# A change to a kernel

A Trainium2 kernel in raw Bass. Each change is traced through the code before it is run; then its result is given, and at the end why.

## The inputs

From the reference program:

~~~python
D_MODEL = 1024
BATCH = 1
SEQ = 256
DEPTH = 2
DEC_BATCH = 8
DEC_SEQ = 1
PAST_LEN = 1024
PAGE_SIZE = 128
N_HEADS = 8
N_KV_HEADS = 2
GROUP = N_HEADS // N_KV_HEADS
HEAD_DIM = 64
WINDOW = 128
ATTN_BLOCK = 128
ROPE_THETA = 10000.0
DN_HEADS = 4
DN_DK = 128
DN_DV = 128
CONV_W = 4
DN_CHUNK = 64
D_FF = 2816
EPS = 1e-6
ATTN_Q = N_HEADS * HEAD_DIM
ATTN_KV = N_KV_HEADS * HEAD_DIM
DN_QK = DN_HEADS * DN_DK
DN_V = DN_HEADS * DN_DV
CONV_DIM = 2 * DN_QK + DN_V
SPLIT_SIZES = (ATTN_Q, ATTN_KV, ATTN_KV, CONV_DIM, DN_V, DN_HEADS, DN_HEADS, D_MODEL, D_MODEL)
IN_COLS = sum(SPLIT_SIZES)
kernel_name = "hybrid_swa_sink_gated_deltanet_macaron_step"
_drawn_inputs = setup_inputs
def setup_inputs(seed: int = 0) -> dict:
    key = jax.random.key(seed)
    ks = jax.random.split(key, 24)
    nrm = jax.random.normal
    f32 = jnp.float32
    dt = jnp.exp(jax.random.uniform(ks[14], (DEPTH, DN_HEADS), minval=math.log(1e-3), maxval=math.log(1e-1)))
    return {
        "x_prompt": nrm(ks[0], (BATCH, SEQ, D_MODEL), f32),
        "x_sample": nrm(ks[1], (DEC_BATCH, DEC_SEQ, D_MODEL), f32),
        "cache_swa_k": nrm(ks[2], (DEPTH, DEC_BATCH, WINDOW, N_KV_HEADS, HEAD_DIM), f32),
        "cache_swa_v": nrm(ks[3], (DEPTH, DEC_BATCH, WINDOW, N_KV_HEADS, HEAD_DIM), f32),
        "state_dn": 0.05 * nrm(ks[4], (DEPTH, DEC_BATCH, DN_HEADS, DN_DK, DN_DV), f32),
        "state_conv": nrm(ks[5], (DEPTH, DEC_BATCH, CONV_W - 1, CONV_DIM), f32),
        "ffn1_norm": 1.0 + 0.02 * nrm(ks[6], (DEPTH, D_MODEL), f32),
        "ffn1_w_gate_up": nrm(ks[7], (DEPTH, D_MODEL, 2 * D_FF), f32) * D_MODEL ** -0.5,
        "ffn1_w_down": nrm(ks[8], (DEPTH, D_FF, D_MODEL), f32) * D_FF ** -0.5,
        "mix_norm": 1.0 + 0.02 * nrm(ks[9], (DEPTH, D_MODEL), f32),
        "w_in": nrm(ks[10], (DEPTH, D_MODEL, IN_COLS), f32) * D_MODEL ** -0.5,
        "q_norm": 1.0 + 0.02 * nrm(ks[11], (DEPTH, HEAD_DIM), f32),
        "k_norm": 1.0 + 0.02 * nrm(ks[12], (DEPTH, HEAD_DIM), f32),
        "attn_sinks": 0.5 * nrm(ks[13], (DEPTH, N_HEADS), f32),
        "conv_w": nrm(ks[15], (DEPTH, CONV_W, CONV_DIM), f32) * CONV_W ** -0.5,
        "dn_A_log": jnp.log(jax.random.uniform(ks[16], (DEPTH, DN_HEADS), minval=1.0, maxval=16.0)),
        "dn_dt_bias": dt + jnp.log(-jnp.expm1(-dt)),
        "dn_out_norm": 1.0 + 0.02 * nrm(ks[17], (DEPTH, DN_DV), f32),
        "w_attn_o": nrm(ks[18], (DEPTH, ATTN_Q, D_MODEL), f32) * ATTN_Q ** -0.5,
        "w_dn_o": nrm(ks[19], (DEPTH, DN_V, D_MODEL), f32) * DN_V ** -0.5,
        "w_out": nrm(ks[20], (DEPTH, D_MODEL, D_MODEL), f32) * D_MODEL ** -0.5,
        "ffn2_norm": 1.0 + 0.02 * nrm(ks[21], (DEPTH, D_MODEL), f32),
        "ffn2_w_gate_up": nrm(ks[22], (DEPTH, D_MODEL, 2 * D_FF), f32) * D_MODEL ** -0.5,
        "ffn2_w_down": nrm(ks[23], (DEPTH, D_FF, D_MODEL), f32) * D_FF ** -0.5,
    }
def setup_inputs(seed=0):
    import zlib
    import numpy as np
    out = dict(_drawn_inputs(seed))
    spreads = {}
    factors = {'ffn1_norm': 3.927,
     'q_norm': 31.858,
     'k_norm': 8.68,
     'attn_sinks': 56.016,
     'dn_out_norm': 28.328,
     'ffn2_norm': 5.007}
    for name, (base, spread) in spreads.items():
        noise = np.random.default_rng([zlib.crc32(name.encode()), seed]).standard_normal(out[name].shape)
        drawn = base * np.exp(spread * noise) if base else spread * noise
        out[name] = __import__('jax').numpy.asarray(drawn.astype(out[name].dtype))
    for name, factor in factors.items():
        out[name] = (out[name] * factor).astype(out[name].dtype)
    return out
~~~

## The kernel

This version passes the check below. Parts that the changes do not touch are left out, as marked.

~~~python
from contextlib import ExitStack
import numpy as np
import concourse.bass as bass
from concourse import mybir
F32 = mybir.dt.float32
F32R = mybir.dt.float32r
ACT = mybir.ActivationFunctionType
ALU = mybir.AluOpType
AX = mybir.AxisListType
P = 128
DEPTH, D_MODEL, D_FF = 2, 1024, 2816
T, B = 256, 8
N = T + B
PAST_LEN, WINDOW = 1024, 128
N_HEADS, N_KV, HEAD_DIM = 8, 2, 64
GROUP = N_HEADS // N_KV
H, DK, CONV_W = 4, 128, 4
# ... lines 18 to 56 left out
LEV_FIRST, DB = 4, 16
# ... lines 58 to 65 left out
    def __init__(self, sem, per_layer, before=0):
        self.sem, self.per_layer, self.before = sem, per_layer, before
    def at(self, layer, n):
        return layer * self.per_layer + (self.before + n)
class Steps:
    def __init__(self, sem, name, plan):
        self.sem, self.n = sem, 0
# ... lines 73 to 79 left out
    def at(self, layer, *name):
        return layer * max(self.seen.values(), default=1) + self.seen.get(name, 1)
def host_constants():
# ... lines 83 to 88 left out
    half = HEAD_DIM // 2
    for m in range(P):
        k = m + half if m % HEAD_DIM < half else m - half
        c[k, K_PERM + m] = -1.0 if m % HEAD_DIM < half else 1.0
        c[m, K_BLK2 + m // HEAD_DIM] = 1
    pos = np.concatenate([np.arange(T), np.full(B, PAST_LEN)]).astype(np.float32)
    inv = (1.0 / (np.float32(10000.0) ** (np.arange(half, dtype=np.float32) / half))).astype(np.float32)
    ang = pos[None] * inv[i % half][:, None]
# ... lines 97 to 101 left out
        at = K_LEV + 64 * (lv - LEV_FIRST)
# ... lines 103 to 151 left out
def host_params(a):
# ... lines 153 to 163 left out
    cw = a["conv_w"].reshape(DEPTH, CONV_W, 3, H, P)[:, :, [1, 0, 2]]
# ... lines 165 to 172 left out
def build(nc, stream, xT, params, consts, outs, ins, plan):
    ctx = ExitStack()
    with ctx:
# ... lines 176 to 207 left out
        def sig(name, per_layer, before=0):
            return Signal(ctx.enter_context(nc.semaphore(name)), per_layer, before)
        w_loaded = [ctx.enter_context(nc.semaphore(f"w_loaded{r}")) for r in range(RING)]
        w_head = sig("w_head", UNITS)
        w_tail = sig("w_tail", UNITS)
        w_used = sig("w_used", UNITS, 1)
# ... lines 214 to 223 left out
        par_ready = sig("par_ready", 1)
        x_done = sig("x_done", 24, 8)
        xh_done = sig("xh_done", 24, 8)
        xl_done = sig("xl_done", 24, 8)
        sq_done = sig("sq_done", 24, 8)
        acc_done = sig("acc_done", 24, 8)
        ss_ready = sig("ss_ready", 3)
        var_ready = sig("var_ready", 3)
        acc_clear = sig("acc_clear", 3, 1)
        rstd_ready = sig("rstd_ready", 3)
        rsb_ready = sig("rsb_ready", 3)
        rs_ready = sig("rs_ready", 3)
        gate_ready = sig("gate_ready", 2 * FT)
        glu_g = sig("glu_g", 2 * FT)
        glu_t = sig("glu_t", 2 * FT)
        glu_a = sig("glu_a", 2 * FT)
        glu_free = sig("glu_free", 2 * FT, RING)
        glu_h = sig("glu_h", 2 * FT)
        glu_hh = sig("glu_hh", 2 * FT)
        h_ready = sig("h_ready", 2 * FT, RING)
        out_ready = sig("out_ready", 12)
# ... lines 245 to 257 left out
        def split_half(L, u, half):
            mid = used_tiles(u) // 2
            if half:
# ... lines 261 to 293 left out
        def pe_spread(L, n):
            nc.tensor.wait_ge(rstd_ready.sem, rstd_ready.at(L, n + 1))
            for b in range(3):
                mm = nc.tensor.transpose(STAT[:, b * THIRD:(b + 1) * THIRD], rst[0:THIRD, b:b + 1].to_broadcast([THIRD, P]),
# ... lines 298 to 397 left out
        def hh_tile(f):
            return tile_of(hh, f) if isinstance(f, int) else hh[:, bass.ds(f * N, N)]
        def hl_tile(f):
            return tile_of(hl, f) if isinstance(f, int) else hl[:, bass.ds(f * N, N)]
# ... lines 402 to 454 left out
                    split_whole(L, u + 1, (u + 1) % RING)
        def act_down(L, ph):
            u0, e0 = (U_D1, U_D2)[ph], (0, 16)[ph]
            col = (C_MIX, C_N1NEXT)[ph]
            for m in range(KT):
                for u in {0: (0,), 1: (1, 2)}[m % 2]:
                    u += u0 + m // 2 * 3
                    split_head(L, u + AHEAD, (u + AHEAD) % RING, (u + AHEAD) // RING)
                act_operand(L, e0 + m, m, col)
        def steps(name):
            return Steps(ctx.enter_context(nc.semaphore(name)), name, plan)
        gt = place("gt", 16 * N, at=arena)
        z = place("z", H * N, at=arena + 16 * N)
        CW = T + 3 + B
        craw_at = arena + 20 * N
        craw = place("craw", 12 * CW, at=craw_at)
        cv_at = craw_at + -(-12 * CW // 8) * 8
        cv = place("cv", 12 * N, at=cv_at)
        top[0] = max(top[0], -(-(cv_at + 12 * N) // 8) * 8)
        mixh = place("mixh", KT * N, F32R, at=craw_at)
        assert KT * N <= 12 * CW
        mixl_v = place("mixl_v", 4 * N, F32R, at=cv_at + 8 * N)
        mixl_z = place("mixl_z", 4 * N, F32R, at=arena + 16 * N)
        act_scr, sq4, k_scr = gt[:, 0:4 * N], gt[:, 4 * N:8 * N], gt[:, 8 * N:9 * N]
        rope_a, rope_b, z_scr = gt[:, 9 * N:10 * N], gt[:, 10 * N:11 * N], gt[:, 11 * N:15 * N]
        crawv = place("crawv", 4 * CW, at=arena + 11 * N)
        assert 4 * CW <= 5 * N
        aq_at = top[0]
        aq = place("aq", 4 * N)
        oah = place("oah", 4 * N, F32R, at=aq_at)
        oal = place("oal", 4 * N, F32R, at=top[0])
        ak, av = place("ak", N), place("av", N)
        kT = place("kT", N)
        cst = place("cst", 12 * 3 * B)
        assert 3 * N + 12 * 3 * B >= 4 * N
        kc = place("kc", B * P)
        vc = place("vc", B * P)
        st_at = top[0] - 2 * B * P
        states = place("states", 2 * B * P, at=st_at)
        rows1 = place("rows1", 256, F32R, at=top[0])
        ktok, vtok = place("ktok", 3 * P), place("vtok", 3 * P)
        otok_at = top[0]
        otok = place("otok", 2 * 512)
        names = ("K", "T", "U", "Y", "B", "P")
        m0T_at = top[0] + 512
        M = [{n: place("m0" + n, 512) for n in names},
             {n: place("m1" + n, 512, at=craw_at + 512 * i) for i, n in enumerate(names)}]
        sm_at = top[0]
        smx = nc.alloc_sbuf_tensor_at("smx", [P, 4 * 384], F32, offset=base0 + 4 * gbuf_at)
        sm = [smx[:, 384 * i:384 * (i + 1)] for i in range(2)]
        ptb = [smx[:, 384 * (2 + i):384 * (3 + i)] for i in range(2)]
        drows = [place("drow0", B * P, F32R, at=craw_at), place("drow1", B * P, F32R, at=craw_at + 2 * 512),
                 place("drow2", B * P, F32R, at=gbuf_at), place("drow3", B * P, F32R, at=otok_at)]
        assert 2 * B * P <= 8 * N and 8 * N <= 5 * 512
# ... lines 509 to 516 stand in the diff
        ba8 = place("ba8", N)
        bt = place("bt", 24)
        small = place("small", 12 * 12)
        x2, ab, e1, lnv, sp_, g_, bet, th, negA, egx = [small[:, 12 * i:12 * (i + 1)] for i in range(10)]
        eg = place("eg", 24)
        kbs, hbs, rqg, btk = place("kbs", 8), place("hbs", 8), place("rqg", 8), place("btk", 8)
        dx, abc = place("dx", 64), place("abc", 64)
        pa_, pb_ = place("pa_", 96), place("pb_", 96)
        stp, sts = place("stp", 36), place("sts", 96)
        st, rkq = place("st", 80), place("rkq", 80)
        kq2, dgs = place("kq2", 64), place("dgs", 64)
        avar, arst = place("avar", 6), place("arst", 6)
        qvar, rqa = place("qvar", 16), place("rqa", 16)
        svar, srst = place("svar", 1), place("srst", 1)
        mx, nm, den, esk, rec = [place(n, 16) for n in ("mx", "nm", "den", "esk", "rec")]
        sT, sl, pts = place("sT", 64), place("sl", 130), place("pts", 64)
        rmat, pvs, oas = [place(n, 32) for n in ("rmat", "pvs", "oas")]
        prod, qsq = place("prod", 64), place("qsq", 64)
        smax, snm, sden, sesk, srec = [place(n, 1) for n in ("smax", "snm", "sden", "sesk", "srec")]
        oss, ovar, orst = place("oss", 8), place("ovar", 8), place("orst", 8)
        qkp, qkb, dlt, tmp32, osq, osv, osr = [place(n, 32) for n in ("qkp", "qkb", "dlt", "tmp32", "osq", "osv", "osr")]
        rows0 = place("rows0", 256, F32R, at=sq_at)
        kstk, dstk = place("kstk", 96, F32R), place("dstk", 96, F32R)
        assert base0 + 4 * top[0] <= nc.sbuf_usable_end, (top[0], nc.sbuf_usable_end)
        win_ready = sig("win_ready", 19)
        win_free = sig("win_free", 38, 2)
        pe_ba, pe_dn, pe_at, pe_sd = steps("pe_ba"), steps("pe_dn"), steps("pe_at"), steps("pe_sd")
        v_ba, v_conv, v_dn, v_at, v_sd = steps("v_ba"), steps("v_conv"), steps("v_dn"), steps("v_at"), steps("v_sd")
        a_ba, a_conv, a_dn, a_at, a_sd = steps("a_ba"), steps("a_conv"), steps("a_dn"), steps("a_at"), steps("a_sd")
        g_mix = steps("g_mix")
        v_gate, a_gate = steps("v_gate"), steps("a_gate")
        pe_ad, v_ad, a_ad = steps("pe_ad"), steps("v_ad"), steps("a_ad")
        d_cst, d_kc, d_vc = sig("d_cst", 16), sig("d_kc", 16), sig("d_vc", 16)
        d_state = [sig("d_state0", 16), sig("d_state1", 16)]
        d_stout = sig("d_stout", 64)
        d_conv = sig("d_conv", 32)
# ... lines 553 to 560 stand in the diff
        ident, ones = con[:, K_ID:K_ID + P], con[:, K_ONES:K_ONES + P]
        def turn(out, src):
            n = src.shape[0]
            if n == P and src.shape[1] == P:
                return TE.transpose(out, src, ident)
            return TE.matmul(out, src, con[0:n, K_ID:K_ID + n], start=True, stop=True)
        def mixl(m):
            return tile_of(mixl_v, m) if m < 4 else tile_of(mixl_z, m - 4)
        def hd4(t):
            return t.rearrange("p (h d) -> p h d", h=4)
        def hs(t, h):
            return t[:, h * P:(h + 1) * P]
        def cvt(group, h):
            n = {"q": 0, "k": 4, "v": 8}[group] + h
            return cv[:, n * N:(n + 1) * N]
        def craw1(i):
            return craw[:, i * CW:(i + 1) * CW] if i < 8 else crawv[:, (i - 8) * CW:(i - 7) * CW]
        def craw4(g):
            return (craw[:, 4 * g * CW:(4 * g + 4) * CW] if g < 2 else crawv[:, :]).rearrange("p (c w) -> p c w", c=4)
        def at_tile(i):
            return ORDER.index(i) + 1
        LAST_IN_CRAW = 1
        def cv4(group):
            n = {"q": 0, "k": 4, "v": 8}[group]
            return cv[:, n * N:(n + 4) * N].rearrange("p (h t) -> p h t", h=4)
        def bc(ap, n):
            return ap.unsqueeze(2).to_broadcast([ap.shape[0], ap.shape[1], n])
        def bcm(ap, n):
            return ap.unsqueeze(1).to_broadcast([ap.shape[0], n, ap.shape[1]])
        def tok(c):
            return slice(c * P, (c + 1) * P)
        BA_, B7 = banks[6], banks[7]
        CB = [(banks[2], banks[3]), (banks[4], banks[5])]
        def pe_win(L, i, mid):
            u, t0 = U_IN + i // 2, KT * (i % 2)
            if i % 2 == 0:
                wait_unit(L, u)
            TE.wait_ge(win_free.sem, win_free.at(L, i - 1))
            for k in range(KT):
                if k == KT // 2:
                    mid()
                for n in range(k, k + 4 if k % 4 == 0 else k):
                    if i == 8:
                        pe_stats(L, "k", n)
                    if i == 15:
                        pe_stats(L, "q", n)
                    if i == 20:
                        pe_q_stats(L, n)
                    if i == 22:
                        pe_s_scores(L, n)
                if i in (31, 32):
                    pe_pred(L, 0, 8 * (i - 31) + k)
                if i in (34, 35):
                    pe_pred(L, 1, 8 * (i - 34) + k)
# ... lines 615 to 717 left out
        def pool_conv_state(L):
            GE.wait_ge(d_cst.sem, d_cst.at(L, 16))
            GE.wait_ge(par_ready.sem, par_ready.at(L, 1))
            c4 = cst[:, :].rearrange("p (t c b) -> p t c b", t=3, c=12)
            pa, pb = [t[:, :].rearrange("p (c b) -> p c b", c=12) for t in (pa_, pb_)]
            for tap in range(CONV_W - 1):
                GE.tensor_tensor(pb if tap else pa, c4[:, tap], conv_w(0, 12, tap),
                                 ALU.mult).then_inc(g_mix.sem, g_mix.mark("mul", tap))
                if tap:
                    GE.wait_ge(g_mix.sem, g_mix.at(L, "mul", tap))
                    GE.tensor_tensor(pa, pa, pb, ALU.add).then_inc(g_mix.sem, g_mix.mark("add", tap))
                    GE.wait_ge(g_mix.sem, g_mix.at(L, "add", tap))
        def pool_conv(L, g):
            GE.wait_ge(win_free.sem, win_free.at(L, at_tile(4 * g + 3)))
            pa, pb = [t[:, 32 * g:32 * g + 32].rearrange("p (c b) -> p c b", c=4) for t in (pa_, pb_)]
            GE.tensor_tensor(pb, craw4(g)[:, :, T + 3:CW], conv_w(4 * g, 4, 3),
                             ALU.mult).then_inc(g_mix.sem, g_mix.mark("new", g))
            GE.wait_ge(g_mix.sem, g_mix.at(L, "new", g))
            GE.tensor_tensor(cv4(GRP[g])[:, :, T:N], pa, pb, ALU.add).then_inc(g_mix.sem, g_mix.mark("conv", g))
        def act_conv(L, g):
            grp = GRP[g]
            SE.wait_ge(v_conv.sem, v_conv.at(L, "tap3", 4 * g + 3))
            SE.wait_ge(g_mix.sem, g_mix.at(L, "conv", g))
# ... lines 741 to 778 left out
        def pool_stats(L, grp):
            o = {"k": 0, "q": 40}[grp]
            GE.wait_ge(v_dn.sem, v_dn.at(L, "ss", grp))
            GE.tensor_tensor(rkq[:, o:o + 8], st[:, o:o + 8], mhalf[:, 0:8], ALU.pow).then_inc(g_mix.sem, g_mix.mark("rsqrt", grp))
        def pool_stats_sample(L, grp):
            o = {"k": 8, "q": 48}[grp]
            GE.wait_ge(v_dn.sem, v_dn.at(L, "ss sample", grp))
            GE.tensor_tensor(rkq[0:32, o:o + 1], st[0:32, o:o + 1], mhalf[0:32, 0:1],
                             ALU.pow).then_inc(g_mix.sem, g_mix.mark("rsqrt sample", grp))
        def dve_q_factor(L):
            VE.wait_ge(g_mix.sem, g_mix.at(L, "rsqrt", "q"))
# ... lines 790 to 792 left out
        def dve_sample_diag(L):
            for n, grp, o in ((0, "k", 8), (1, "q", 48)):
                VE.wait_ge(g_mix.sem, g_mix.at(L, "rsqrt sample", grp))
# ... lines 796 to 808 left out
        def dve_decay_lhs(L, c):
            for h in range(H):
                VE.tensor_scalar(hs(M[c]["B"], h), con[:, K_LE:K_LE + P], g_[:, 4 * c + h:4 * c + h + 1], None,
                                 ALU.mult).then_inc(v_dn.sem, v_dn.mark("tg", c, h))
        def act_decay_lhs(L, c):
            SE.wait_ge(a_conv.sem, a_conv.at(L, "stage", LAST_IN_CRAW))
            SE.wait_ge(g_mix.sem, g_mix.at(L, "conv", LAST_IN_CRAW))
            SE.wait_ge(v_conv.sem, v_conv.at(L, "tap3", 4 * LAST_IN_CRAW + 3))
            SE.wait_ge(v_ba.sem, v_ba.at(L, "g"))
            for h in range(H):
                SE.activation(hs(M[c]["B"], h), con[:, K_LE:K_LE + P], ACT.Copy,
                              scale=g_[:, 4 * c + h:4 * c + h + 1]).then_inc(a_dn.sem, a_dn.mark("tg", c, h))
        def pe_decay(L, c):
            if c:
                TE.wait_ge(a_dn.sem, a_dn.at(L, "tg", c, 3))
            else:
                TE.wait_ge(v_dn.sem, v_dn.at(L, "tg", c, 3))
            for h in range(H):
                mm = TE.matmul(hs(CB[c][0], h), hs(M[c]["B"], h), con[:, K_GT:K_GT + P], start=True, stop=True)
            mm.then_inc(pe_dn.sem, pe_dn.mark("D", c))
        def act_decay(L, c):
            SE.wait_ge(pe_dn.sem, pe_dn.at(L, "D", c))
            SE.activation(M[c]["P"][:, :], CB[c][0][:, :], ACT.Exp).then_inc(a_dn.sem, a_dn.mark("E", c))
        def dve_decay(L, c):
            VE.wait_ge(a_dn.sem, a_dn.at(L, "E", c))
            VE.tensor_tensor(hd4(M[c]["P"][:, :]), hd4(M[c]["P"][:, :]), bcm(con[:, K_TRIL:K_TRIL + P], 4),
                             ALU.mult).then_inc(v_dn.sem, v_dn.mark("E", c))
        def pe_turn(L, c, src, bank, name, wait):
            TE.wait_ge(wait[0].sem, wait[0].at(L, *wait[1]))
            for h in range(H):
                mm = TE.transpose(hs(bank, h), src(h), ident)
            mm.then_inc(pe_dn.sem, pe_dn.mark(name, c))
        def pe_k_turn(L, c):
            TE.wait_ge(a_dn.sem, a_dn.at(L, "E", c))
            pe_turn(L, c, lambda h: cvt("k", h)[:, tok(c)], CB[c][0], "k tok", (v_conv, ("silu", 0)))
        def act_K(L, c):
            SE.wait_ge(pe_dn.sem, pe_dn.at(L, "k tok", c))
            SE.copy(M[c]["K"][:, :], CB[c][0][:, :]).then_inc(a_dn.sem, a_dn.mark("K", c))
        def dve_k_factor(L):
            VE.wait_ge(g_mix.sem, g_mix.at(L, "rsqrt", "k"))
            VE.scalar_tensor_tensor(out=hbs[:, :], in0=bet[:, 0:8], scalar=0.5, in1=rkq[:, 0:8], op0=ALU.mult,
                                    op1=ALU.mult).then_inc(v_dn.sem, v_dn.mark("hb"))
            VE.wait_ge(v_dn.sem, v_dn.at(L, "hb"))
            VE.scalar_tensor_tensor(out=btk[:, :], in0=hbs[:, :], scalar=2.0, in1=rkq[:, 0:8], op0=ALU.mult,
                                    op1=ALU.mult).then_inc(v_dn.sem, v_dn.mark("btk"))
        def kraw(c, h):
            return cvt("k", h)[:, tok(c)]
        def pe_kk(L, c):
            TE.wait_ge(a_dn.sem, a_dn.at(L, "K", c))
            for h in range(H):
                mm = TE.matmul(hs(CB[c][0], h), kraw(c, h), kraw(c, h), start=True, stop=True)
            mm.then_inc(pe_dn.sem, pe_dn.mark("kk", c))
        def dve_A(L, c):
            VE.wait_ge(pe_dn.sem, pe_dn.at(L, "kk", c))
            VE.wait_ge(v_dn.sem, v_dn.at(L, "E", c))
            VE.wait_ge(v_dn.sem, v_dn.at(L, "btk"))
            for h in range(H):
                VE.scalar_tensor_tensor(out=hs(M[c]["Y"], h), in0=hs(CB[c][0], h), scalar=btk[:, 4 * c + h:4 * c + h + 1],
                                        in1=hs(M[c]["P"], h), op0=ALU.mult, op1=ALU.mult).then_inc(v_dn.sem, v_dn.mark("A", c, h))
        def pe_B(L, c):
            pe_turn(L, c, lambda h: hs(M[c]["Y"], h), CB[c][1], "B", (v_dn, ("A", c, 3)))
# ... lines 870 to 902 stand in the diff
                GE.wait_ge(g_mix.sem, g_mix.at(L, "sub", c, j - 1))
                GE.tensor_tensor(p, bc(a[:, j + 1:DB, j], j + 1), bcm(t[:, j, 0:j + 1], m),
                                 ALU.mult).then_inc(g_mix.sem, g_mix.mark("prod", c, j))
                GE.wait_ge(g_mix.sem, g_mix.at(L, "prod", c, j))
# ... lines 907 to 922 stand in the diff
                mm = TE.transpose(hs(CB[c][0], h), hs(M[c]["T"], h), ident)
            mm.then_inc(pe_dn.sem, pe_dn.mark(f"U{LEV_FIRST - 1}", c))
        def even(t, h, s):
            return hs(t, h).rearrange("p (n two e) -> p n two e", two=2, e=s)[:, :, 0]
        def pe_Y(L, c, lv):
            TE.wait_ge(a_dn.sem, a_dn.at(L, "U", c, lv - 1))
            for h in range(H):
                mm = TE.matmul(CB[c][0][:, 64 * h:64 * h + 64], hs(M[c]["B"], h), even(M[c]["T"], h, 2 ** lv),
                               start=True, stop=True)
            mm.then_inc(pe_dn.sem, pe_dn.mark("Y", c, lv))
        def dve_Y(L, c, lv):
            VE.wait_ge(pe_dn.sem, pe_dn.at(L, "Y", c, lv))
            VE.tensor_tensor(hd4(M[c]["Y"][:, 0:256]), hd4(CB[c][0][:, 0:256]),
                             bcm(con[:, K_LEV + 64 * (lv - LEV_FIRST):K_LEV + 64 * (lv - LEV_FIRST) + 64], 4),
                             ALU.mult).then_inc(v_dn.sem, v_dn.mark("Y", c, lv))
        def pe_Z(L, c, lv):
            TE.wait_ge(v_dn.sem, v_dn.at(L, "Y", c, lv))
            TE.wait_ge(a_dn.sem, a_dn.at(L, "U", c, lv - 1))
            for h in range(H):
                if lv == 6:
                    mm = TE.matmul(CB[c][1][0:64, 64 * h:64 * h + 64], M[c]["Y"][:, 64 * h:64 * h + 64],
                                   hs(M[c]["U"], h)[:, 64:128], start=True, stop=True)
                else:
                    mm = TE.matmul(CB[c][1][:, 64 * h:64 * h + 64], hs(M[c]["U"], h), M[c]["Y"][:, 64 * h:64 * h + 64],
                                   start=True, stop=True)
            mm.then_inc(pe_dn.sem, pe_dn.mark("Z", c, lv))
        def dve_Z(L, c, lv):
            VE.wait_ge(pe_dn.sem, pe_dn.at(L, "Z", c, lv))
            if lv == 6:
                t = hd4(M[c]["U"][0:64, :])[:, :, 64:128]
                VE.tensor_tensor(t, t, hd4(CB[c][1][0:64, 0:256]), ALU.subtract).then_inc(v_dn.sem, v_dn.mark("T", c, lv))
                return
            s = 2 ** lv
            t = M[c]["T"][:, :].rearrange("p (n two e) -> p n two e", two=2, e=s)[:, :, 0]
            VE.tensor_tensor(t, t, CB[c][1][:, 0:256].rearrange("p (n e) -> p n e", e=s),
                             ALU.subtract).then_inc(v_dn.sem, v_dn.mark("T", c, lv))
        def pe_U(L, c, lv):
            pe_turn(L, c, lambda h: hs(M[c]["T"], h), CB[c][0], f"U{lv}", (v_dn, ("T", c, lv)))
        def act_U(L, c, lv):
            SE.wait_ge(pe_dn.sem, pe_dn.at(L, f"U{lv}", c))
            SE.copy(M[c]["U"][:, :], CB[c][0][:, :]).then_inc(a_dn.sem, a_dn.mark("U", c, lv))
        QKB = BA_
        def pe_qk_product(L, c):
            TE.wait_ge(v_conv.sem, v_conv.at(L, "silu", 1))
            if c:
                TE.wait_ge(a_dn.sem, a_dn.at(L, "PT", 0))
            else:
                TE.wait_ge(a_at.sem, a_at.at(L, "vtok"))
            for h in range(H):
                mm = TE.matmul(hs(QKB, h), cvt("q", h)[:, tok(c)], kraw(c, h), start=True, stop=True)
            mm.then_inc(pe_dn.sem, pe_dn.mark("qk", c))
        def dve_qk(L, c):
            VE.wait_ge(pe_dn.sem, pe_dn.at(L, "qk", c))
            VE.wait_ge(v_dn.sem, v_dn.at(L, "rq"))
            for h in range(H):
                VE.scalar_tensor_tensor(out=hs(M[c]["P"], h), in0=hs(QKB, h), scalar=rkq[:, 40 + 4 * c + h:41 + 4 * c + h],
                                        in1=hs(M[c]["P"], h), op0=ALU.mult, op1=ALU.mult).then_inc(v_dn.sem, v_dn.mark("P", c, h))
# ... lines 980 to 983 left out
            SE.copy(M[c]["P"][:, :], QKB[:, :]).then_inc(a_dn.sem, a_dn.mark("PT", c))
        def pe_v_turn(L, c):
            TE.wait_ge(v_dn.sem, v_dn.at(L, "T", c, 6))
            pe_turn(L, c, lambda h: cvt("v", h)[:, tok(c)], CB[c][1], "v tok", (v_conv, ("silu", 2)))
        def dve_bV(L, c):
            VE.wait_ge(pe_dn.sem, pe_dn.at(L, "v tok", c))
            VE.wait_ge(a_dn.sem, a_dn.at(L, "K", c))
            VE.tensor_tensor(hd4(M[c]["B"][:, :]), hd4(CB[c][1][:, :]), bc(hbs[:, 4 * c:4 * c + 4], P),
                             ALU.mult).then_inc(v_dn.sem, v_dn.mark("bV", c))
            if c:
                VE.wait_ge(pe_dn.sem, pe_dn.at(L, "Z", c, 6))
                VE.tensor_tensor(hd4(M[c]["T"][:, :]), hd4(M[c]["K"][:, :]), bc(kbs[:, 4 * c:4 * c + 4], P),
                                 ALU.mult).then_inc(v_dn.sem, v_dn.mark("Kb"))
            VE.tensor_tensor(hd4(M[c]["Y"][:, :]), hd4(M[c]["K"][:, :]), bc(eg[:, 8 + 4 * c:12 + 4 * c], P),
                             ALU.mult).then_inc(v_dn.sem, v_dn.mark("Kdec", c))
        def pe_u0(L):
            TE.wait_ge(v_dn.sem, v_dn.at(L, "Kdec", 1))
            TE.wait_ge(v_dn.sem, v_dn.at(L, "T", 0, 6))
            TE.wait_ge(v_dn.sem, v_dn.at(L, "T", 1, 6))
            for h in range(H):
                mm = TE.matmul(hs(CB[0][0], h), hs(M[0]["U"], h), hs(M[0]["B"], h), start=True, stop=True)
            mm.then_inc(pe_dn.sem, pe_dn.mark("u0"))
            for h in range(H):
# ... lines 1007 to 1012 left out
            SE.activation(M[0]["T"][:, :], CB[1][1][:, :], ACT.Copy, scale=-1.0).then_inc(a_dn.sem, a_dn.mark("wT"))
        def pe_S1(L):
            TE.wait_ge(a_dn.sem, a_dn.at(L, "u0"))
            for h in range(H):
                mm = TE.matmul(hs(CB[0][0], h), hs(M[0]["Y"], h), hs(M[0]["K"], h), start=True, stop=True)
            mm.then_inc(pe_dn.sem, pe_dn.mark("S1"))
            for h in range(H):
# ... lines 1020 to 1027 left out
        def pe_u1(L):
            TE.wait_ge(a_dn.sem, a_dn.at(L, "S1"))
            for h in range(H):
# ... lines 1031 to 1033 left out
            for h in range(H):
# ... lines 1035 to 1039 left out
        def dve_qS(L):
            VE.wait_ge(pe_dn.sem, pe_dn.at(L, "qS"))
            VE.tensor_tensor(hd4(M[0]["P"][:, :]), hd4(CB[1][1][:, :]), bc(rqg[:, 4:8], P),
                             ALU.mult).then_inc(v_dn.sem, v_dn.mark("qS"))
        def pe_o1(L):
            TE.wait_ge(a_dn.sem, a_dn.at(L, "u1"))
            TE.wait_ge(v_dn.sem, v_dn.at(L, "o", 0))
            for h in range(H):
                mm = TE.matmul(hs(CB[0][1], h), hs(M[1]["P"], h), hs(M[1]["K"], h), start=True, stop=True)
            mm.then_inc(pe_dn.sem, pe_dn.mark("o1"))
            for h in range(H):
                mm = TE.matmul(hs(CB[0][0], h), hs(M[1]["Y"], h), hs(M[1]["K"], h), start=True, stop=True)
            mm.then_inc(pe_dn.sem, pe_dn.mark("S2"))
        def dve_o1(L):
# ... lines 1054 to 1057 left out
            for h in range(H):
                VE.scalar_tensor_tensor(out=hs(M[0]["K"], h), in0=hs(M[0]["U"], h), scalar=eg[:, 20 + h:21 + h],
                                        in1=hs(CB[0][0], h), op0=ALU.mult, op1=ALU.add).then_inc(v_dn.sem, v_dn.mark("S2", h))
        def act_onorm(L, c):
            SE.wait_ge(v_dn.sem, v_dn.at(L, "o", c))
            for h in range(H):
                SE.activation(hs(M[0][("T", "Y")[c]], h), hs(M[c]["B"], h), ACT.Square,
# ... lines 1065 to 1068 left out
        def pool_onorm(L):
            GE.wait_ge(v_dn.sem, v_dn.at(L, "ovar"))
            GE.tensor_tensor(orst[:, :], ovar[:, :], mhalf[:, 0:8], ALU.pow).then_inc(g_mix.sem, g_mix.mark("orst"))
        def dve_oscale(L):
            VE.wait_ge(g_mix.sem, g_mix.at(L, "orst"))
            for c in range(2):
                VE.tensor_tensor(hd4(M[c]["B"][:, :]), hd4(M[c]["B"][:, :]), bc(orst[:, 4 * c:4 * c + 4], P),
                                 ALU.mult).then_inc(v_dn.sem, v_dn.mark("on", c))
# ... lines 1077 to 1082 left out
        def dve_oT(L, c):
# ... lines 1084 to 1087 left out
            VE.tensor_tensor(z4[:, :, tok(c)], hd4(CB[1][c][:, :]), z4[:, :, tok(c)],
# ... lines 1089 to 1135 left out
        def pool_k(L):
            GE.wait_ge(v_at.sem, v_at.at(L, "kvar"))
            GE.tensor_tensor(arst[:, :], avar[:, :], mhalf[:, 0:6], ALU.pow).then_inc(g_mix.sem, g_mix.mark("k rsqrt"))
# ... lines 1139 to 1144 left out
        def dve_k_norm(L):
            VE.wait_ge(pe_at.sem, pe_at.at(L, "k tok"))
            VE.wait_ge(g_mix.sem, g_mix.at(L, "k rsqrt"))
# ... lines 1148 to 1192 left out
        def dve_q_sq(L):
            VE.wait_ge(a_at.sem, a_at.at(L, "q sq", 3))
            for kv in range(2):
                half = slice(64 * kv, 64 * kv + 64)
                VE.tensor_copy(qsq[half, 32 * kv:32 * kv + 32].rearrange("p (t b) -> p t b", t=4),
                               sq4.rearrange("p (h t) -> p h t", h=4)[half, :, T:N]).then_inc(v_at.sem, v_at.mark("q sq", kv))
# ... lines 1199 to 1209 left out
        def dve_q_stats(L):
# ... lines 1211 to 1214 left out
            for kv in range(2):
                half = slice(64 * kv, 64 * kv + 64)
                VE.tensor_copy(qsq[half, 32 * kv:32 * kv + 32].rearrange("p (t b) -> p t b", t=4),
                               aq[:, :].rearrange("p (t n) -> p t n", t=4)[half, :, T:N]).then_inc(v_at.sem, v_at.mark("q both", kv))
            for kv in range(2):
                half = slice(64 * kv, 64 * kv + 64)
                VE.tensor_tensor(prod[half, 32 * kv:32 * kv + 32].rearrange("p (t b) -> p t b", t=4),
                                 aq[:, :].rearrange("p (t n) -> p t n", t=4)[half, :, T:N], bcm(kT[half, T:N], 4),
                                 ALU.mult).then_inc(v_at.sem, v_at.mark("prod", kv))
        def pool_q(L):
            GE.wait_ge(v_at.sem, v_at.at(L, "svar"))
            GE.tensor_tensor(rqa[:, :], qvar[:, :], mhalf[:, 0:16], ALU.pow).then_inc(g_mix.sem, g_mix.mark("q rsqrt"))
            GE.tensor_tensor(srst[0:64, :], svar[0:64, :], mhalf[0:64, 0:1], ALU.pow).then_inc(g_mix.sem, g_mix.mark("s rsqrt"))
        def pe_s_scores(L, b):
# ... lines 1229 to 1232 left out
            if b == B - 1:
                TE.wait_ge(v_at.sem, v_at.at(L, "prod", 1))
                TE.matmul(BA_[0:64, 64:65], prod[:, :], one_col, start=True, stop=True).then_inc(pe_at.sem, pe_at.mark("s scores"))
        def dve_q_scale(L):
            VE.wait_ge(g_mix.sem, g_mix.at(L, "q rsqrt"))
            VE.tensor_scalar(rqa[:, :], rqa[:, :], HEAD_DIM ** -0.5, None, ALU.mult).then_inc(v_at.sem, v_at.mark("rqa"))
        def dve_s_scores(L):
            VE.wait_ge(pe_at.sem, pe_at.at(L, "s scores"))
            VE.tensor_copy(sT[:, :], BA_[:, 0:64]).then_inc(v_at.sem, v_at.mark("sT"))
            VE.wait_ge(g_mix.sem, g_mix.at(L, "s rsqrt"))
# ... lines 1243 to 1289 left out
        def dve_s_pv(L):
            VE.wait_ge(pe_at.sem, pe_at.at(L, "s pv"))
            for kv in range(2):
                half = slice(64 * kv, 64 * kv + 64)
                mm = VE.tensor_tensor(oas[half, :], BA_[half, 352 + 32 * kv:384 + 32 * kv], pvs[half, :], ALU.add)
            mm.then_inc(v_at.sem, v_at.mark("oas"))
        def pe_scores(L, p):
# ... lines 1297 to 1304 left out
            for kv, half in enumerate(halves):
                TE.matmul(banks[6 + kv][:, 0:P], q[half, 0:P], kT[half, 0:P], start=True, stop=True)
            for kv, half in enumerate(halves):
                TE.matmul(banks[6 + kv][:, P:3 * P], q[half, P:T], kT[half, 0:T], start=True,
# ... lines 1309 to 1362 left out
                VE.tensor_tensor(o3, o3, bc(rec[:, 8 * b:8 * b + 8], HEAD_DIM), ALU.mult).then_inc(v_at.sem, v_at.mark("on", b))
# ... lines 1364 to 1368 left out
                TE.wait_ge(v_at.sem, v_at.at(L, "on", b))
# ... lines 1370 to 1491 left out
                TE.wait_ge(v_sd.sem, v_sd.at(L, "on"))
# ... lines 1493 to 1517 left out
        def pool_onorm_sample(L):
            GE.wait_ge(v_sd.sem, v_sd.at(L, "osv"))
            GE.tensor_tensor(osr[0:32, 0:1], osv[0:32, 0:1], mhalf[0:32, 0:1], ALU.pow).then_inc(g_mix.sem, g_mix.mark("osr"))
        def dve_o_diag(L):
            VE.wait_ge(g_mix.sem, g_mix.at(L, "osr"))
# ... lines 1523 to 1530 left out
            VE.tensor_tensor(tmp32[:, :], tmp32[:, :], banks[3][:, 160:192], ALU.mult).then_inc(v_sd.sem, v_sd.mark("on"))
            VE.wait_ge(v_sd.sem, v_sd.at(L, "on"))
# ... lines 1533 to 1589 left out
        def pe_slot(L, s):
# ... lines 1591 to 1599 left out
            for c, s0 in ((0, LEV0), (1, LEV1)):
                if s == s0 - 1:
                    pe_U0(L, c)
                if s0 <= s < s0 + 8:
                    (pe_Y, pe_Z, pe_U)[(s - s0) % 3](L, c, (s - s0) // 3 + LEV_FIRST)
# ... lines 1605 to 1683 left out
        def dve_levels(L, s):
            for c, s0 in ((0, LEV0), (1, LEV1)):
                if s0 <= s < s0 + 8 and (s - s0) % 3 < 2:
                    (dve_Y, dve_Z)[(s - s0) % 3](L, c, (s - s0) // 3 + LEV_FIRST)
# ... lines 1688 to 1801 left out
        def act_levels(L, s):
            for c, s0 in ((0, LEV0), (1, LEV1)):
                if s0 - 1 <= s < s0 + 8 and (s - s0) % 3 == 2:
                    act_U(L, c, (s - s0) // 3 + LEV_FIRST)
        def act_slot(L, s):
# ... lines 1807 to 1817 left out
            if s == 19:
                act_decays(L)
            if s in (11, 25, 41):
                act_stage(L, (11, 25, 41).index(s))
            if s == 26:
                act_conv(L, 1)
            if s == 28:
                act_decay(L, 1)
                act_conv_sq(L, 1)
                act_v_tok(L)
            if s == 31:
                act_q_sq(L, 0)
            if s == 33:
                act_q_sq(L, 1)
            if s == 35:
                act_PT(L, 0)
            if s == 37:
                act_q_sq(L, 3)
            if s == 44:
                act_z(L)
                act_conv_out(L)
            for p in range(4):
                if s == 52 + 5 * p:
                    act_exp(L, 2 * p)
                if s == 53 + 5 * p:
                    act_exp(L, 2 * p + 1)
                if s == 54 + 5 * p:
                    act_probs(L, 2 * p)
                if s == 55 + 5 * p:
                    act_pv(L, 2 * p)
                    act_probs(L, 2 * p + 1)
                if s == 56 + 5 * p:
                    act_pv(L, 2 * p + 1)
            if s == 52:
                act_states_in(L, 0)
            if s == 57:
                act_u0(L)
            if s == 58:
                act_S1(L)
            if s == 59:
                act_u1(L)
            if s == 61:
                act_onorm(L, 0)
                act_onorm(L, 1)
                act_states_in(L, 1)
            if s == 66:
                act_s2_out(L)
                act_rows(L, 0)
            if s >= 49 and s % 4 == 1 and (s - 49) // 4 < 7:
                act_gate(L, (s - 49) // 4)
            if s == 73:
                act_oa(L)
            if s == 75:
                act_gate(L, 7)
# ... lines 1872 to 1886 stand in the diff
            if s == 36:
                act_q_sq(L, 2)
            if s == 38:
                act_PT(L, 1)
            if s == 71:
                act_sink(L)
            if s == 41:
                act_kv_out(L)
            if s == 74:
                act_rows(L, 1)
            if s == 27:
                act_decay_lhs(L, 1)
            if s == 48:
                act_s_soft(L)
            if s == 17:
                act_K(L, 0)
            if s == 29:
                act_K(L, 1)
            if s == 32:
                act_B(L, 1)
        def pool_slot(L, s):
# ... lines 1908 to 1914 stand in the diff
                pool_stats_sample(L, "k")
                pool_stats_sample(L, "q")
            if s == 41:
                pool_q(L)
            if s == 62:
                pool_onorm(L)
            if s == 31:
                pool_stats(L, "q")
            if s == 24:
                pool_k(L)
            if s == 73:
                pool_onorm_sample(L)
        def act_loads(L):
            SE.dma_start(cst[:, :], ins["cst"][L, :, :]).then_inc(d_cst.sem, 16)
            SE.dma_start(kc[:, :], ins["kct"][L, :, :]).then_inc(d_kc.sem, 16)
            SE.dma_start(vc[:, :], ins["vct"][L, :, :]).then_inc(d_vc.sem, 16)
        def act_stage(L, g):
            SE.copy(stp[:, 12 * g:12 * g + 12].rearrange("p (c t) -> p c t", c=4), craw4(g)[:, :, T:T + 3])
            SE.copy(sts[:, 32 * g:32 * g + 32].rearrange("p (c b) -> p c b", c=4),
                    craw4(g)[:, :, T + 3:CW]).then_inc(a_conv.sem, a_conv.mark("stage", g))
        def act_conv_out(L):
            SE.wait_ge(a_conv.sem, a_conv.at(L, "stage", 2))
            SE.dma_start(outs["convp"][L, :, :], stp[:, :]).then_inc(d_conv.sem, 16)
            SE.dma_start(outs["convs"][L, :, 24 * B:36 * B], sts[:, :]).then_inc(d_conv.sem, 16)
        def act_kv_out(L):
            SE.wait_ge(v_at.sem, v_at.at(L, "ktok"))
            SE.wait_ge(a_at.sem, a_at.at(L, "vtok"))
            for name, t in (("k", ktok), ("v", vtok)):
                SE.dma_start(outs[name + "p"][L, :, :], t[:, P:2 * P]).then_inc(d_kv.sem, 16)
                SE.dma_start(outs[name + "s"][L, :, WINDOW - 1, :], t[0:B, 2 * P:3 * P]).then_inc(d_kv.sem, 16)
        def act_states_in(L, r):
            if r == 0:
                SE.wait_ge(pe_at.sem, pe_at.at(L, "s pv"))
            else:
                SE.wait_ge(pe_dn.sem, pe_dn.at(L, "qS"))
            SE.dma_start((states, states2)[r][:, :], ins["states"][L, :, r * 2 * B * P:(r + 1) * 2 * B * P]
                         ).then_inc(d_state[r].sem, 16)
        def act_s2_out(L):
            SE.wait_ge(v_dn.sem, v_dn.at(L, "S2", 3))
            SE.dma_start(outs["dnp"][L, :, :], M[0]["K"][:, :]).then_inc(d_s2.sem, 16)
        def act_out_done(L):
            for s in (d_conv, d_kv, d_s2, d_stout):
                SE.wait_ge(s.sem, s.at(L, s.per_layer))
        def pe_mix(L):
            TE.wait_ge(consts_in, 16)
            pe_ba_product(L)
            pe_sums(L, 1)
            for i in range(W_IN_TILES):
                if i == 0:
                    pe_win(L, 0, lambda: None)
                else:
                    pe_win(L, i, lambda: (pe_spread(L, 1) if i == 1 else None, pe_slot(L, 2 * i)))
                pe_slot(L, 2 * i + 1)
            for m, branch in ((0, "a"), (1, "a"), (0, "d"), (1, "d")):
# ... lines 1969 to 2084 left out
        def _(sp):
# ... lines 2086 to 2091 left out
            half = KT * P
            sp.dma_start(raw[:, 0:half], stream[0][:, 0:half]).then_inc(first_loaded, 16)
            for n in (0, 2):
                sp.dma_start(x[:, 2 * n * N:2 * (n + 1) * N], xT[:, 2 * n * N:2 * (n + 1) * N]).then_inc(x_in[n], 16)
            sp.dma_start(raw[:, half:2 * half], stream[0][:, half:2 * half]).then_inc(w_loaded[0], 16)
# ... lines 2097 to 2111 left out
        def _(pool):
            nc.gpsimd.memset(mhalf[:, :], -0.5).then_inc(ready0, 1)
            pool.wait_ge(ready0, 9)
            for L in range(DEPTH):
                g_mix.layer()
# ... lines 2117 to 2172 left out
        def _(dve):
# ... lines 2174 to 2177 left out
            nc.vector.memset(prod[:, :], 0.0).then_inc(ready0, 1)
# ... lines 2179 to 2222 left out
def kernel(**inputs):
# ... lines 2224 to 2228 left out
    conv = a["state_conv"].reshape(DEPTH, B, CONV_W - 1, 3, H, P)[:, :, :, [1, 0, 2]]
    arrays = {
# ... lines 2231 to 2239 left out
        "states": a["state_dn"].transpose(0, 3, 2, 1, 4).reshape(DEPTH, DK, H * B * DK).copy(),
    }
    shapes = {
# ... lines 2243 to 2245 left out
        "dnp": (DEPTH, DK, H * DK), "dns": (DEPTH, DK, H * B * DK),
# ... lines 2247 to 2249 left out
    for _ in range(2):
        nc = bacc.Bacc("TRN2", target_bir_lowering=False, num_devices=1)
        args = {k: nc.dram_tensor(k, v.shape, F32, kind="ExternalInput").ap() for k, v in arrays.items()}
        outs = {k: nc.dram_tensor("out_" + k, s, F32, kind="ExternalOutput").ap() for k, s in shapes.items()}
# ... lines 2254 to 2257 left out
    def conv_rows(t, n):
        t = t.reshape(DEPTH, P, 3, H, 3, n)[:, :, [1, 0, 2]]
        return t.transpose(0, 5, 4, 2, 3, 1).reshape(DEPTH, n, 3, 12 * P)
    return (y[:T].reshape(1, T, D_MODEL), y[T:].reshape(B, 1, D_MODEL),
            r["out_kp"].reshape(DEPTH, 1, WINDOW, *heads), r["out_vp"].reshape(DEPTH, 1, WINDOW, *heads),
            r["out_dnp"].reshape(DEPTH, 1, DK, H, DK).transpose(0, 1, 3, 2, 4), conv_rows(r["out_convp"], 1),
            r["out_ks"].reshape(DEPTH, B, WINDOW, *heads), r["out_vs"].reshape(DEPTH, B, WINDOW, *heads),
            r["out_dns"].reshape(DEPTH, DK, H, B, DK).transpose(0, 3, 2, 1, 4), r["out_convs"].reshape(DEPTH, P, 3, 3, H, B)[:, :, :, [1, 0, 2]].transpose(0, 5, 2, 3, 4, 1).reshape(DEPTH, B, 3, 12 * P))
~~~

## The check

Each version is built for the chip and then run in the instruction-level simulator with its race detector on. The run must end, and the outputs must be finite and agree with the reference within bounds. A version can fail by a data race, a semaphore race, a deadlock, NaN or inf, wrong values, a read of memory that it has not written, or a refusal by the build. The simulator fills memory that was never written with NaN and refuses most reads of bytes that still belong to an earlier tile. The race detector takes semaphore waits and drains, with what follows from them, as order. Queue order serves between TensorE's matmuls and transposes, except in the row-tile case below; on another engine it does not order a compute instruction's write after an earlier compute instruction's read, whatever the distance. It also counts as data races, when nothing orders them, two engines on one PSUM bank and 32-partition quadrant, reads included; two matmuls from different row tiles of one tiling mode into one bank and quadrant; and two Pool instructions in which different Q7 cores both read or both write the same 16 partitions, the cores being counted from each operand's start partition. A wait on an engine's compute instruction covers its earlier compute instructions. Most reads of SBUF or PSUM bytes last written under another tensor's name are refused, padding included.

## Change 1, to the kernel above

~~~diff
--- before.py
+++ after.py
@@ -509,8 +509,9 @@
         dblk = nc.alloc_sbuf_tensor_at("dblk", [P, DB * DB], F32, offset=base0 + 4 * gbuf_at)
         dinv = nc.alloc_sbuf_tensor_at("dinv", [P, DB * DB], F32, offset=base0 + 4 * (gbuf_at + DB * DB))
         dtmp = nc.alloc_sbuf_tensor_at("dtmp", [P, DB * DB // 4], F32, offset=base0 + 4 * (gbuf_at + 2 * DB * DB))
-        a_dram = [nc.dram_tensor(f"a_dram{c}", (P, H * P), F32, kind="Internal").ap() for c in range(2)]
-        t_dram = [nc.dram_tensor(f"t_dram{c}", (P, H * P), F32, kind="Internal").ap() for c in range(2)]
+        HSTEP = P * P + P
+        a_dram = [nc.dram_tensor(f"a_dram{c}", (H, HSTEP), F32, kind="Internal").ap() for c in range(2)]
+        t_dram = [nc.dram_tensor(f"t_dram{c}", (H, HSTEP), F32, kind="Internal").ap() for c in range(2)]
         states2 = nc.alloc_sbuf_tensor_at("states2", [P, 2 * B * P], F32, offset=base0 + 4 * cv_at)
         odh = place("odh", H * N, F32R, at=m0T_at)
         odl = place("odl", H * N, F32R, at=m0T_at + 4 * N)
@@ -553,8 +554,8 @@
         d_kv = sig("d_kv", 64)
         d_s2 = sig("d_s2", 16)
         d_zero = ctx.enter_context(nc.semaphore("d_zero"))
-        d_aout, d_ain = sig("d_aout", 32), sig("d_ain", 128)
-        d_tout, d_tin = sig("d_tout", 128), sig("d_tin", 32)
+        d_aout, d_ain = sig("d_aout", 32), sig("d_ain", 32)
+        d_tout, d_tin = sig("d_tout", 32), sig("d_tin", 32)
         d_shift = ctx.enter_context(nc.semaphore("d_shift"))
         TE, VE, SE, GE = nc.tensor, nc.vector, nc.scalar, nc.gpsimd
         one_col = con[:, K_ONES:K_ONES + 1]
@@ -870,33 +871,32 @@
         def act_B(L, c):
             SE.wait_ge(pe_dn.sem, pe_dn.at(L, "B", c))
             SE.copy(M[c]["B"][:, :], CB[c][1][:, :]).then_inc(a_dn.sem, a_dn.mark("B", c))
-        def blocks(t, c, h):
-            n = P // DB
-            return bass.AP(t[c].tensor, h * P, [[DB * H * P + DB, n], [H * P, DB], [1, DB]])
+        def blocks(t, c):
+            return bass.AP(t[c].tensor, 0, [[DB * P + DB, H * P // DB], [P, DB], [1, DB]])
+        def matrices(t, c):
+            return bass.AP(t[c].tensor, 0, [[P, P], [HSTEP, H], [1, P]])
         def act_zero_dram(L):
             SE.wait_ge(ready0, 9)
+            half = P // 2
             for c in range(2):
-                SE.dma_start(t_dram[c].rearrange("p (r e) -> p r e", e=64),
-                             prod[:, :].unsqueeze(1).to_broadcast([P, H * P // 64, 64])).then_inc(d_zero, 16)
+                for h in range(H):
+                    SE.dma_start(bass.AP(t_dram[c].tensor, h * HSTEP, [[P, P], [half, 2], [1, half]]),
+                                 prod[:, :].unsqueeze(1).to_broadcast([P, 2, half])).then_inc(d_zero, 16)
         def act_A_out(L, c):
             SE.wait_ge(v_dn.sem, v_dn.at(L, "A", c, 3))
-            SE.dma_start(a_dram[c], M[c]["Y"][:, :]).then_inc(d_aout.sem, 16)
-        def act_A_in(L, c):
-            SE.wait_ge(d_aout.sem, d_aout.at(L, 16 * c + 16))
-            if c:
-                SE.wait_ge(g_mix.sem, g_mix.at(L, "solved", 0))
-            for h in range(H):
-                SE.dma_start(dblk[8 * h:8 * h + 8, :].rearrange("p (i j) -> p i j", i=DB),
-                             blocks(a_dram, c, h)).then_inc(d_ain.sem, 16)
+            SE.dma_start(matrices(a_dram, c), hd4(M[c]["Y"][:, :])).then_inc(d_aout.sem, 16)
+        def pool_A_in(L, c):
+            GE.wait_ge(d_aout.sem, d_aout.at(L, 16 * c + 16))
+            GE.dma_start(dblk[0:H * P // DB, :].rearrange("p (i j) -> p i j", i=DB), blocks(a_dram, c)).then_inc(d_ain.sem, 16)
         def pool_solve(L, c):
             n = H * P // DB
             a, t = [x[0:n, :].rearrange("p (i j) -> p i j", i=DB) for x in (dblk, dinv)]
             if c:
-                GE.wait_ge(d_tout.sem, d_tout.at(L, 64))
+                GE.wait_ge(d_tout.sem, d_tout.at(L, 16))
             GE.memset(dinv[0:n, :], 0.0).then_inc(g_mix.sem, g_mix.mark("zero", c))
             GE.wait_ge(g_mix.sem, g_mix.at(L, "zero", c))
             GE.memset(dinv[0:n, ::DB + 1], 1.0).then_inc(g_mix.sem, g_mix.mark("sub", c, -1))
-            GE.wait_ge(d_ain.sem, d_ain.at(L, 64 * c + 64))
+            GE.wait_ge(d_ain.sem, d_ain.at(L, 16 * c + 16))
             for j in range(DB - 1):
                 m = DB - 1 - j
                 p = dtmp[0:n, 0:m * (j + 1)].rearrange("p (i k) -> p i k", i=m)
@@ -907,16 +907,14 @@
                 name = ("sub", c, j) if j < DB - 2 else ("solved", c)
                 GE.tensor_tensor(t[:, j + 1:DB, 0:j + 1], t[:, j + 1:DB, 0:j + 1], p,
                                  ALU.subtract).then_inc(g_mix.sem, g_mix.mark(*name))
-        def act_T_out(L, c):
+        def pool_T_out(L, c):
             if L == 0 and c == 0:
-                SE.wait_ge(d_zero, 32)
-            SE.wait_ge(g_mix.sem, g_mix.at(L, "solved", c))
-            for h in range(H):
-                SE.dma_start(blocks(t_dram, c, h), dinv[8 * h:8 * h + 8, :].rearrange("p (i j) -> p i j", i=DB)
-                             ).then_inc(d_tout.sem, 16)
-        def act_T_in(L, c):
-            SE.wait_ge(d_tout.sem, d_tout.at(L, 64 * c + 64))
-            SE.dma_start(M[c]["T"][:, :], t_dram[c]).then_inc(d_tin.sem, 16)
+                GE.wait_ge(d_zero, 128)
+            GE.wait_ge(g_mix.sem, g_mix.at(L, "solved", c))
+            GE.dma_start(blocks(t_dram, c), dinv[0:H * P // DB, :].rearrange("p (i j) -> p i j", i=DB)).then_inc(d_tout.sem, 16)
+        def pool_T_in(L, c):
+            GE.wait_ge(d_tout.sem, d_tout.at(L, 16 * c + 16))
+            GE.dma_start(hd4(M[c]["T"][:, :]), matrices(t_dram, c)).then_inc(d_tin.sem, 16)
         def pe_U0(L, c):
             TE.wait_ge(d_tin.sem, d_tin.at(L, 16 * c + 16))
             for h in range(H):
@@ -1872,15 +1870,8 @@
                 act_od(L)
             if s == 42:
                 act_conv(L, 2)
-            for c, s0 in ((0, 22), (1, 32)):
-                if s == s0:
-                    act_A_out(L, c)
-                if s == s0 + 2:
-                    act_A_in(L, c)
-                if s == (30, 42)[c]:
-                    act_T_out(L, c)
-                if s == (32, 44)[c]:
-                    act_T_in(L, c)
+            if s in (22, 32):
+                act_A_out(L, (22, 32).index(s))
             if s == 22:
                 act_k_sq(L)
                 act_B(L, 0)
@@ -1908,7 +1899,11 @@
             if s in (9, 25, 40):
                 pool_conv(L, (9, 25, 40).index(s))
             if s in (25, 34):
-                pool_solve(L, (25, 34).index(s))
+                c = (25, 34).index(s)
+                pool_A_in(L, c)
+                pool_solve(L, c)
+                pool_T_out(L, c)
+                pool_T_in(L, c)
             if s == 17:
                 pool_stats(L, "k")
             if s == 32:
~~~

### Trace

1. The hunks in order.
   - Hunk 1: `a_dram`, `t_dram` go from (128, 512) to (H, HSTEP), HSTEP = 16512.
   - Hunk 2: `d_ain` goes from 128 to 32 per layer, `d_tout` from 128 to 32. `d_aout` and `d_tin` stay at 32.
   - Hunk 3: `blocks` covers all heads and `matrices` is new. `act_zero_dram` issues 8 DMAs. `act_A_out` writes through `matrices`. A_in moves from ACT to Pool as one DMA, and the solve's waits are rescaled.
   - Hunk 4: T_out and T_in move to Pool, one DMA each. `d_zero` is waited at 128.
   - Hunk 5: ACT keeps only A_out, at slots 22 and 32.
   - Hunk 6: Pool runs A_in, solve, T_out and T_in back to back at slots 25 and 34.

2. Addresses. `matrices` puts (p, h, e) at 128p + 16512h + e. `blocks` puts (n, i, j) at 2064n + 128i + j. Since 8 * 2064 = 16512, n = 8 is the start of head 1. n = 9 is 16512 + 2064, which is row 16, column 16 of head 1. The last, n = 31, i = j = 15, is 63984 + 1920 + 15 = 65919, which is 3 * 16512 + 16383. This is inside 4 * 16512 = 66048. The 128-word pad after each head is named by neither pattern. Shapes agree: 32 x 16 x 16 with `dblk[0:32]`, and 128 x 4 x 128 with `hd4`. Everything is F32. The SBUF sides step partitions only in dim 0, so they are legal for DMA.

3. Zeroing. For each c and h, [[128,128],[64,2],[1,64]] fills 16384 words of that head, and the broadcast source is [128,2,64]. Eight DMAs give 8 * 16 = 128, the value that `GE.wait_ge(d_zero, 128)` asks for. It is the full total, so no partial mix can meet it. Only diagonal blocks are overwritten later, so layer 1 keeps its zeros.

4. Does the removed ACT wait on `d_zero` leave DVE's write of `prod` unordered with the zeroing reads? Pool waits for 128 before T_out(0), and `pool_stats(L, "q")` at slot 31 follows on Pool. `dve_q_factor` waits for that mark. The "rq" mark is needed by `dve_qk(0)`, whose product ACT copies at slot 35. The `prod` writes come with the attention q statistics, where ACT's `act_q_sq(L, 3)` is at slot 37. The order appears restored through `g_mix`, although the exact DVE slot is left out.

5. Reuse of `dblk` and `dinv`. A_in(1) overwrites `dblk`, and the explicit wait on ("solved", 0) is gone from A_in. However, Pool's own T_out(0) contains `GE.wait_ge(g_mix.sem, g_mix.at(L, "solved", c))` earlier on the same queue. That wait covers the reads by the tensor ops. `dinv` is cleared for c = 1 after `d_tout` 16, which T_in(0) also waited for. Both close. The first `dblk` write against older `gbuf` users is behind A(0), which follows kk(0), which follows ACT's K(0).

6. `d_ain` and `d_tout`. Pool waits 16 on `d_ain` in solve(0) before it issues A_in(1). It waits 16 on `d_tout` in T_in(0) before T_out(1). Each wait has just one DMA that can meet it, so these two counts are clean. DRAM data is ordered too: `a_dram` is read after `d_aout`, and `t_dram` after `d_tout`.

7. `d_aout` needs the same question: can anything besides A_out(0) raise it while Pool waits for 16? The old ACT ran A_in(0) at slot 24, whose wait `d_aout` >= 16 stood on the ACT queue before A_out(1) at slot 32. That wait now stands on Pool. ACT's A_out(1) has only `SE.wait_ge(v_dn.sem, v_dn.at(L, "A", c, 3))`. A(1) follows kk(1), K(1) and E(1). The Pool marks printed as feeding ACT before slot 32 include ("conv", 1), which Pool makes before A_in(0) in slot 25. A later Pool mark reaching DVE before A(1) would be "rsqrt q" from slot 31; where `dve_q_factor` stands relative to `dve_A(L, 1)` is left out. This is a likely but not fully proven unordered increment.

8. `d_tin` next. Both T_in DMAs increment it by 16, and PE waits `d_tin.at(L, 16)` in `pe_U0(L, 0)`. Formerly T_in(1) was issued by ACT at slot 44, after ACT's `act_U` waits on PE's level products for c = 0, hence after PE's wait for 16. Now T_in(1) is at Pool slot 34, and Pool never waits on `d_tin` itself. Its waits between the two T_in are `v_dn` "ss" for q, "ss sample" for k and q, `d_aout` 32, `d_ain` 32, "solved" 1 and `d_tout` 32.

9. Could one of those imply that PE has passed U0(0)? In the passing version T_in(0) was issued in ACT slot 32, and `act_levels` copies U3 in slot LEV0 - 1, so U0(0) cannot sensibly be placed before slot 32. A(1) depends on `pe_kk(L, 1)`, which precedes `pe_B(L, 1)`, whose result ACT takes at slot 32. ACT issues A_out(1) in that slot ahead of B(1). So `d_aout` 32 rests on PE work before U0(0). The q statistics come from PE's i = 15, slots 30 and 31. `d_ain`, "solved" and `d_tout` are Pool's own chain. LEV0 and the DVE slots are left out, but nothing printed connects PE's wait to T_in(1).

10. Consequence with values, for two DMAs in flight on one semaphore. If the first were incomplete at, say, 12 of 16 when the second is issued, four early completions of the second would bring the semaphore to 16. In that case an engine waiting for 16 would read the first's destination before all of it has landed. The Trainium skill's DMA page warns of exactly this for two DMAs in flight sharing one semaphore: only the full increment of one DMA means its data landed, and a shared count can be filled by the next one. Issuing both from Pool does not by itself order their completions. A detector working from waits does not count duration as order.

11. Deadlock check. Pool slot 25 now blocks on `d_aout` 16 from ACT slot 22, then on its own DMAs. ("conv", 1), which ACT needs at slot 26, is made before that. Slot 34 waits on ACT slot 32, which needs A(1) and not Pool slot 34. PE's U0(1) waits for `d_tin` 32, reached after slot 34. No cycle appears.

12. Weighing. Layout, totals, `dblk` reuse and zeroing all hold. The likely fault is that `d_aout` lost the wait that kept one DMA in flight at a time (wait on Pool, increments issued by ACT). `d_aout` is met first, at Pool slot 25 of layer 0, if the hidden DVE order leaves it open. Values would probably be right in a plain run, so the expected first failure is a semaphore race. The remaining doubt is the left-out DVE and level slots.

Verdict before the run: it fails with a semaphore race (chance of passing: 14 in 100).

### Result

The version failed with a semaphore race.

~~~text
SemaphoreRace: Activation (I-961) increments semaphore 173:d_aout from 16 to 32 and is not ordered after Pool (I-274)'s wait for it >= 16, which can be met by Activation (I-912) (incremented it to 16) and also by this update: on hardware the wait may pass after either.
~~~

## Trying a fix

Step 7 found it: I-961 is layer 0's A_out(1), raising `d_aout` from 16 to 32; I-912 is A_out(0); I-274 is Pool's A_in(0) wait. Step 8's `d_tin` is split as well. Each chunk needs its own semaphore, keeping Pool's DMAs and avoiding extra engine waits.

~~~diff
--- before.py
+++ after.py
@@ -555,6 +555,6 @@
         d_s2 = sig("d_s2", 16)
         d_zero = ctx.enter_context(nc.semaphore("d_zero"))
-        d_aout, d_ain = sig("d_aout", 32), sig("d_ain", 32)
-        d_tout, d_tin = sig("d_tout", 32), sig("d_tin", 32)
+        d_aout, d_tin = [[sig(f"{name}{c}", 16) for c in range(2)] for name in ("d_aout", "d_tin")]
+        d_ain, d_tout = sig("d_ain", 32), sig("d_tout", 32)
         d_shift = ctx.enter_context(nc.semaphore("d_shift"))
         TE, VE, SE, GE = nc.tensor, nc.vector, nc.scalar, nc.gpsimd
@@ -885,7 +885,7 @@
         def act_A_out(L, c):
             SE.wait_ge(v_dn.sem, v_dn.at(L, "A", c, 3))
-            SE.dma_start(matrices(a_dram, c), hd4(M[c]["Y"][:, :])).then_inc(d_aout.sem, 16)
+            SE.dma_start(matrices(a_dram, c), hd4(M[c]["Y"][:, :])).then_inc(d_aout[c].sem, 16)
         def pool_A_in(L, c):
-            GE.wait_ge(d_aout.sem, d_aout.at(L, 16 * c + 16))
+            GE.wait_ge(d_aout[c].sem, d_aout[c].at(L, 16))
             GE.dma_start(dblk[0:H * P // DB, :].rearrange("p (i j) -> p i j", i=DB), blocks(a_dram, c)).then_inc(d_ain.sem, 16)
         def pool_solve(L, c):
@@ -915,7 +915,7 @@
         def pool_T_in(L, c):
             GE.wait_ge(d_tout.sem, d_tout.at(L, 16 * c + 16))
-            GE.dma_start(hd4(M[c]["T"][:, :]), matrices(t_dram, c)).then_inc(d_tin.sem, 16)
+            GE.dma_start(hd4(M[c]["T"][:, :]), matrices(t_dram, c)).then_inc(d_tin[c].sem, 16)
         def pe_U0(L, c):
-            TE.wait_ge(d_tin.sem, d_tin.at(L, 16 * c + 16))
+            TE.wait_ge(d_tin[c].sem, d_tin[c].at(L, 16))
             for h in range(H):
                 mm = TE.transpose(hs(CB[c][0], h), hs(M[c]["T"], h), ident)
~~~

Each split semaphore rises by 16 once a layer, so chunk 1 cannot meet chunk 0's wait. Layer 1's increments follow layer 0's waits through PE's `pe_U0` and the later `kk` and A. `d_ain` and `d_tout` keep 32, since Pool waits between their DMAs. Two more semaphores are needed. The main doubt is a data race the first message hid, over `prod` or the `gbuf_at` space, where left-out slots decide; both likely stay ordered. Chance of passing: 84 in 100.

The patched version passed the check.

The run confirms that the patched version passes the check; it was not run on a chip. The patch cures the reported fault and gives up nothing of the change; it costs two more semaphores. No run tested the `d_tin` lines alone. "Each chunk needs its own semaphore" is too strong: an ACT wait on `d_aout` before A_out(1) would also order the increment.

## Why change 1 failed

Where a wait counts a DMA's increment, an increment that it did not count is safe only when it is ordered after the wait or after the increments that the wait counted. In the passing kernel `act_A_in(L, 0)` stood on ACT between the two A_out, and its wait supplied that order.

The Trainium skill's DMA page gives the hardware side: a shared semaphore can be filled by a later DMA's early completions. On a chip Pool could then read `a_dram` for c = 0 before all of it has landed. That needs A_out(0) to be still in flight about ten slots later, which is unlikely in time but not excluded (not run).

The trace in hindsight. The forecast was right, and step 7 decided it. One list is short: step 8's Pool waits between the two T_in omit `d_tout` 16 and the solve's own `g_mix` waits; neither involves PE.

The result settles step 7's doubt: no hidden placement of `dve_q_factor` orders A_out(1) after Pool's wait. Steps 4, 8 and 9 rested on left-out DVE or level slots. `d_tin` is not named by the message; in the patched version `pe_U0` waits on `d_tin[c]`. Step 4's order of `prod` is consistent with the patched version, which keeps those lines.

To carry over. When a DMA's wait moves to another engine's queue, check whether that wait also held back the next increment of the same semaphore. If nothing else orders that increment after the wait, or after the increments that the wait counted, add such an order or give each DMA in flight its own semaphore.
